# A change to a kernel

A Trainium2 kernel in raw Bass. Each change is traced through the code before it is run; then its result is given, and at the end why.

## The inputs

From the reference program:

~~~python
D_MODEL = 1024
BATCH = 1
SEQ = 512
DEPTH = 1
N_META = 16
BLOCK = 128
MLA_HEADS = 8
QK_NOPE = 64
QK_ROPE = 32
V_HEAD = 64
Q_LORA = 256
KV_LORA = 128
ROPE_THETA = 10000.0
MLA_WIDTH = MLA_HEADS * V_HEAD
CONV_CH = 512
CONV_K = 31
CONV_WIDTH = CONV_CH
MIX_WIDTH = MLA_WIDTH + CONV_WIDTH
IN_COLS = 2 * CONV_CH + Q_LORA + KV_LORA + QK_ROPE
N_KEYS = 128
N_EXPERTS = N_KEYS * N_KEYS
PEER_HEADS = 8
PEER_DK = 128
PEER_DK_HALF = PEER_DK // 2
PEER_TOPK = 16
PEER_CHUNK = 128
NORM_EPS = 1e-6
N_HEADS = 16
HEAD_DIM = 64
ATTN_WIDTH = N_HEADS * HEAD_DIM
KV_LATENT = 128
IDX_HEADS = 8
IDX_DIM = 64
TOPK_MAX = 256
Q_BLOCK = 128
RNN_WIDTH = 1024
RNN_BLOCKS = 16
RNN_BLOCK_DIM = RNN_WIDTH // RNN_BLOCKS
CONV_WIDTH_2 = 4
LRU_C = 8.0
SPLITS = (ATTN_WIDTH, KV_LATENT, IDX_HEADS * IDX_DIM, IDX_DIM, IDX_HEADS, ATTN_WIDTH, RNN_WIDTH, RNN_WIDTH, 2 * D_MODEL)
IN_WIDTH = sum(SPLITS)
_drawn_inputs = setup_inputs
def setup_inputs(seed=0):
    out = dict(first_inputs(seed))
    for name, value in second_inputs(seed + 1).items():
        if name != "x":
            out[name + "_2"] = value
    return out
def setup_inputs(seed=0):
    import zlib
    import numpy as np
    out = dict(_drawn_inputs(seed))
    spreads = {}
    factors = {'g_q': 3.404,
     'g_conv_ln': 2.803,
     'b_conv_ln': 3.157,
     'g_out_attn': 3.22,
     'g_out_conv': 3.092,
     'g_ffn_norm': 5.393,
     'norm_gain_2': 3.874,
     'b_merge_2': 28.15,
     'kv_norm_gain_2': 8.0,
     'idx_ln_gain_2': 5.772,
     'idx_ln_bias_2': 6.702,
     'conv_b_2': 7.345,
     'b_rg_a_2': 64.0,
     'b_rg_x_2': 64.0,
     'final_norm_gain_2': 31.141}
    for name, (base, spread) in spreads.items():
        noise = np.random.default_rng([zlib.crc32(name.encode()), seed]).standard_normal(out[name].shape)
        drawn = base * np.exp(spread * noise) if base else spread * noise
        out[name] = __import__('jax').numpy.asarray(drawn.astype(out[name].dtype))
    for name, factor in factors.items():
        out[name] = (out[name] * factor).astype(out[name].dtype)
    return out
~~~

## The kernel

This version passes the check below. Parts that the changes do not touch are left out, as marked.

~~~python
from contextlib import ExitStack
import numpy as np
import concourse.bass as bass
from concourse import mybir
F32 = mybir.dt.float32
F32R = mybir.dt.float32r
BF16 = mybir.dt.bfloat16
U32 = mybir.dt.uint32
ALU = mybir.AluOpType
ACT = mybir.ActivationFunctionType
AX = mybir.AxisListType
D = 1024
META = 16
S = 512
T = META + S
KT = D // 128
# ... lines 17 to 31 left out
SPILLED = 9
DENSE_AT = (0, 2, 4, 7, 9, 11, 14)
ORDER = []
for _n in range(N_GROUPS):
    _dense = sum(_n > _d for _d in DENSE_AT)
    ORDER.append(SPILLED + _dense if _n in DENSE_AT else _n - _dense)
# ... lines 38 to 43 stand in the diff
PADC = 14
QUADS = 8
HCOLS = 544
# ... lines 47 to 54 left out
def expert_steps():
    for i in range(8):
        yield "U", 0, i
    for n in range(N_GROUPS):
        for m in range(8):
            if n + 1 < N_GROUPS:
                if m == 0:
                    yield "U", n + 1, 0
                if m < 7:
# ... lines 64 to 71 stand in the diff
        if what == "V" or ORDER[n] >= SPILLED:
            crowded = what == "V" and n + 1 < N_GROUPS and ORDER[n + 1] < SPILLED
            cost.append(0 if (what, n) == ("U", 0) else 7 if crowded else 10)
            if (what, n, i) == ("V", N_GROUPS - 2, 3):
# ... lines 76 to 88 left out
        self.count, self.counts, self.planned = 0, {}, False
    def tell(self, *events):
        self.count += self.step
        for event in events:
            self.counts[event] = self.count
        return self.sem, self.step
    def at(self, *event):
        event = event[0] if len(event) == 1 else event
        return self.sem, self.counts[event] if self.planned else 1
class Plan:
    def step(self, *args, **kwargs):
        return self
    wait_ge = then_inc = dma_start = matmul = transpose = activation = copy = mul = sqrt = memset = step
    tensor_tensor = tensor_scalar = scalar_tensor_tensor = tensor_tensor_scan = tensor_reduce = step
    tensor_copy = reciprocal = max = max_index = match_replace = indirect_dma_start = step
# ... lines 104 to 110 stand in the diff
        s = Signal(ctx.enter_context(nc.semaphore(name)), step)
        signals.append(s)
        return s
    def sb(stack, name, shape, dt=F32):
        return stack.enter_context(nc.sbuf_tensor(name, shape, dt))
    banks = [ctx.enter_context(nc.psum_tensor(f"bank{i}", [128, 512], F32)) for i in range(4)]
    wide = [ctx.enter_context(nc.psum_tensor(f"wide{i}", [128, 1024], F32)) for i in range(2)]
    h = sb(ctx, "h", [128, KT, T])
    X = ExitStack()
    XH = sb(X, "XH", [128, KT, T], F32R)
    XL = sb(X, "XL", [128, KT, T], F32R)
    X.close()
    below_XH = sb(ctx, "below_XH", [128, KT, T])
    xtok = below_XH[:, :, 0:FETCH]
    below_XL = sb(ctx, "below_XL", [128, KT, T])
# ... lines 126 to 130 left out
    ident = cst[:, 0:128]
# ... lines 132 to 141 left out
    tmp = [sb(ctx, f"tmp{i}", [128, T]) for i in range(3)]
    sq = [sb(ctx, f"sq{i}", [128, T]) for i in range(2)]
    tmps = tmp + sq
    diag = sb(ctx, "diag", [128, 5, 128])
# ... lines 146 to 148 left out
    hx = [h[:, k, META:T] for k in range(KT)]
# ... lines 150 to 183 left out
    tapw = [PTall[:, 0:1024], Pall[:, 2 * T:2 * T + 1024],
            below_XH[:, :, :].rearrange("p k t -> p (k t)")[:, 2 * T:2 * T + 1024], flat_XL[:, T:T + 1024]]
    A.close()
    P = ExitStack()
    fetched = [sb(P, f"fetched{i}", [128, D]) for i in range(NEARLY)]
# ... lines 189 to 194 stand in the diff
    sv = sb(B, "sv", [128, 16, 16])
    siu = sb(B, "siu", [128, 16, 16], U32)
    sie = sb(B, "sie", [128, 16, 16], U32)
    code = sb(B, "code", [128, 2, 16], U32)
# ... lines 199 to 207 left out
    ijg = sb(B, "ijg", [128, 3, 128])
# ... lines 209 to 213 left out
    gs = [sb(B, f"gs{i}", [128, 128, 32]) for i in range(2)]
# ... lines 215 to 219 left out
    gates = ijg[:, 2, :].rearrange("p (h k) -> p h k", h=8)
    B.close()
    C = ExitStack()
    WTH = [sb(C, f"WTH{i}", [128, 8, REST], F32R) for i in range(2)]
    WTL = [sb(C, f"WTL{i}", [128, 8, REST], F32R) for i in range(2)]
# ... lines 225 to 284 left out
    def sum_of(bank, j, rows=128):
        return bank[0:rows, SUM_COLS * j:SUM_COLS * (j + 1)]
    def sums_of(bank, a, b, rows=128):
# ... lines 288 to 304 left out
    st_a = [signal(f"st_a{i}", 16) for i in range(3)]
    ld_g = [signal(f"ld_g{i}", 16) for i in range(3)]
    ld_a = [signal(f"ld_a{i}", 16) for i in range(5)]
    st_out = signal("st_out", 16)
    w_hi, w_lo, w_lo_dve = signal("w_hi"), signal("w_lo"), signal("w_lo_dve")
    gemm = signal("gemm")
# ... lines 311 to 328 left out
    qp_made, key_mm, routed, gate_exp = signal("qp_made"), signal("key_mm"), signal("routed"), signal("gate_exp")
    ijg_mm, ijg_made = signal("ijg_mm"), signal("ijg_made")
    hot, hot_gate, iota_out = signal("hot"), signal("hot_gate"), signal("iota_out")
    scat_mm, scat_out = signal("scat_mm"), signal("scat_out")
# ... lines 333 to 338 stand in the diff
    idx_out, idx_step, idx_mm = signal("idx_out"), signal("idx_step"), signal("idx_mm")
    relued, summed, topped = signal("relued"), signal("summed"), signal("topped")
# ... lines 341 to 347 left out
        signal(x) for x in ("lat_recip", "lat_norm", "lat_turned", "lat_o", "lat_gated"))
# ... lines 349 to 358 left out
    U_STEPS = [(n, i) for what, n, i in EXPERTS if what == "U"]
    U_AT = {ni: j for j, ni in enumerate(U_STEPS)}
    ROUTE_STEPS = 26
    bank_of = {}
# ... lines 363 to 369 stand in the diff
    def q_of(m):
# ... lines 371 to 377 stand in the diff
        return (w_lo_dve if on_vector(n) else w_lo).at(n)
    def buffer_of(row):
        if row < EARLY_PICKS:
            return row % NEARLY, row - NEARLY if row >= NEARLY else None
        x = row - EARLY_PICKS
        return x % NFETCH, row - NEARLY if x < NEARLY else row - NFETCH if x >= NFETCH else None
    def active(n, i):
        return (bank_of["U", 0, i] if n == 0 else tmps[U_AT[n, i] % 5])[:, 0:REST]
# ... lines 386 to 388 left out
    def tensor(pe):
# ... lines 390 to 402 left out
        def passes(o, s, xh, xl, a, b, x_ready, ks, shift, *told):
            for n, k in enumerate(ks):
                for sig, event in (x_ready(k) if x_ready else ()):
                    pe.wait_ge(*sig.at(event))
                c = (k + shift) * 128
                w1, w2 = wh[s][:, c:c + 128], wl[s][:, c:c + 128]
                x1, x2 = xh[:, k, a:b], xl[:, k, a:b]
                pe.matmul(o, w1, x1, start=n == 0, stop=False)
# ... lines 411 to 417 stand in the diff
            pe.wait_ge(*low_of(n))
# ... lines 419 to 425 stand in the diff
            for j, (a, m) in enumerate(tts):
                mm = pe.matmul(sum_of(bank, col + j, m), src[0:rows, a:a + m], ones[0:rows, 0:SUM_COLS],
                               start=first and j == 0, stop=last, skip_group_check=True)
            mm.then_inc(*sums.tell(name))
        def broadcast(name, n, bank):
            for j, (a, m) in enumerate(token_tiles(n)):
                pe.wait_ge(*spread.at(name, j))
                mm = pe.matmul(bank[:, a:a + m], ones[0:m, :], diag[0:m, j, 0:m], start=True, stop=True)
# ... lines 434 to 441 stand in the diff
        def first_products():
            bs = [[next_bank(("in", i, j), (z_out, ("in", i, j))) for j in range(2)] for i in range(2)]
            for i, k in [(0, 0)] + [(i, k + 1 - i) for k in range(KT - 1) for i in range(2)] + [(1, KT - 1)]:
# ... lines 445 to 504 left out
        def project_q(hd, bank=banks[2], key=2):
# ... lines 506 to 510 left out
        def project_k(pair, half, bank=banks[2], key=2):
# ... lines 512 to 515 left out
        def scores(n):
# ... lines 517 to 525 left out
            for a, b in [(0, min(cols, 512))] + ([(512, cols)] if cols > 512 else []):
                pe.matmul(wb[:, a:b], qb[:, qt * 128:qt * 128 + 128], kb[:, a:b], start=True, stop=False,
                          skip_group_check=True)
                da, db = max(a, d0), min(b, cols)
                mm = pe.matmul(wb[:, da:db], identb[:, :], cmaskb[:, da - d0:db - d0], start=False, stop=True,
                               skip_group_check=True)
            mm.then_inc(*scored.tell(n))
        def turn(n):
            qt = UNITS[n][1]
            P = Pb[n % 4]
# ... lines 536 to 541 left out
        def values(*units):
# ... lines 543 to 550 left out
            for i in range(qt):
                for v, pt, o in two:
                    pe.matmul(o, v[:, 1 + i, :], pt[:, i * 128:i * 128 + 128], start=False, stop=False,
                              skip_group_check=True)
            for n, (v, pt, o) in zip(units, two):
                pe.matmul(o, v[:, 1 + qt, :], pt[:, qt * 128:qt * 128 + 128], start=False, stop=True,
                          skip_group_check=True).then_inc(*valued.tell(n))
# ... lines 558 to 758 left out
        spilled = [0]
        def spill_steps():
            for n in range(SPILLED * 8):
# ... lines 762 to 765 left out
                bank_of["spill", n] = banks[b]
                w1s, w2s = wh[tile[0] % NSPLIT], wl[tile[0] % NSPLIT]
                for k in range(KT):
# ... lines 769 to 778 stand in the diff
                        spilled[0] += 1
                    stepped[0] += 1
                    yield
        stepped, steps_of_spills = [0], spill_steps()
        def spill():
            for _ in range(KT - stepped[0] % KT):
                next(steps_of_spills)
        def ahead(steps):
            while stepped[0] < min(steps, SPILLED * 8 * KT):
                next(steps_of_spills)
        def pick():
            pass
        drive_routing(route, spill, spilled, scatter, pick, ahead)
# ... lines 792 to 809 stand in the diff
        product(FH, FL, *full(("kx",), (idx_step, ("kx",))), x_ready=fresh_ready)
        pe.wait_ge(*h_added.at("rows"))
# ... lines 812 to 822 left out
        bank = next_bank("wx", (idx_out, ("wx",)))
# ... lines 824 to 828 left out
        bank = next_bank("mean", (idx_step, "centred"))
# ... lines 830 to 910 left out
        for what in ("q", "ga"):
# ... lines 912 to 966 left out
        def values2(n):
# ... lines 968 to 974 left out
            for i in range(qt + 1):
                mm = pe.matmul(o, ckv[:, i, :], ePT[n % 3][:, i * 128:i * 128 + 128], start=i == 0, stop=i == qt,
                               skip_group_check=True)
            mm.then_inc(*lat_mm.tell(("v", n)))
        def out_head(hd):
# ... lines 980 to 983 left out
            pe.matmul(PAIR[b0:b0 + 64, :], uv[:, hd, :], tmp[hd % 2][:, 0:512], start=True, stop=True,
                      skip_group_check=True).then_inc(*lat_mm.tell(("o", hd)))
# ... lines 986 to 1055 left out
        for m in range(5):
            product(mixed_high, mixed_low, *full(("out2", m), (h_added, ("out2", m))),
                    x_ready=mix2_ready if m == 0 else None)
# ... lines 1059 to 1076 left out
    def drive_routing(route, spill, spilled, scatter, pick, ahead=None):
        for tt in range(2):
# ... lines 1079 to 1088 left out
                pass
        picks = 10
# ... lines 1091 to 1112 stand in the diff
        tile = [0]
        def split_hi(n):
# ... lines 1115 to 1117 left out
            if n >= NSPLIT:
                act.wait_ge(*gemm.at("tile", n - NSPLIT))
            act.copy(wh[n % NSPLIT][:, :], wraw[n % NRAW][:, :]).then_inc(*w_hi.tell(n))
# ... lines 1121 to 1210 left out
        def soften(n):
# ... lines 1212 to 1215 left out
            act.activation(Pb[n % 4][:, 0:cols], wide[n % 2][:, 0:cols], ACT.Exp, bias=mx[n % 6][:, 0:1],
                           accum_out=mx[n % 6][:, 1:2]).then_inc(*softened.tell(n))
# ... lines 1218 to 1337 left out
        def scatter(t0):
            blk = t0 // 32
            def gate(q):
# ... lines 1341 to 1344 left out
            now = t0 // 4
# ... lines 1346 to 1348 left out
            for q in range(now, now + 2):
                act.wait_ge(*scat_mm.at(q))
                if blk > 1:
                    act.wait_ge(*st_g[blk % 2].at(blk - 2))
# ... lines 1353 to 1358 left out
        spilled = [0]
        def spill():
            n = spilled[0]
            spilled[0] += 1
            stream()
# ... lines 1364 to 1370 stand in the diff
            early[0] += 1
        drive_routing(route, spill, spilled, scatter, pick)
        for half in range(2):
            act.wait_ge(*routed.at(3, "replaced", half))
        act.copy(wide[0][:, :].rearrange("p (k d) -> p k d", k=KT), xtok).then_inc(*xtok_out.tell("psum"))
        act.wait_ge(*scat_mm.at(REST // 4 - 1))
        def final_squares(m):
            act.wait_ge(*h_added.at("V", N_GROUPS - 1, m))
# ... lines 1379 to 1386 left out
        made, product_no = [early[0]], [0]
        def picks_after():
            for _ in range(PICKS_AT[product_no[0]]):
# ... lines 1390 to 1402 stand in the diff
                if ORDER[n] >= SPILLED:
                    stream()
# ... lines 1405 to 1411 stand in the diff
                    weigh_hi(n, x)
                if ORDER[n] >= SPILLED:
                    picks_after()
                continue
            if i == 7 or n + 1 == N_GROUPS or ORDER[n + 1] >= SPILLED:
# ... lines 1417 to 1424 stand in the diff
                if i == 7:
                    warm_sqrt()
# ... lines 1427 to 1431 left out
        def high_parts(*ks):
            for k in ks:
                act.wait_ge(*scaled.at("two", k))
                act.copy(XH[:, k, 0:512], tmps[k % 5][:, 0:512]).then_inc(*x_hi.tell(("two", k)))
# ... lines 1436 to 1607 left out
    def vector(dve):
        def inverse_of(name, n, slot, after=None):
# ... lines 1610 to 1618 left out
        def diagonals(name, n, slot, after=None, ones_at=ident, factor=None):
# ... lines 1620 to 1634 left out
        def minus_high(lo, src, hi):
            return dve.tensor_tensor(lo, src, hi.bitcast(F32), ALU.subtract)
# ... lines 1637 to 1869 left out
            dve.tensor_tensor(qp[:, k, :], bank_of["qp", k][:, :], rb[:, 0:512], ALU.mult).then_inc(*qp_made.tell(k))
# ... lines 1871 to 1876 left out
        def route(tt):
# ... lines 1878 to 1947 left out
            dve.scalar_tensor_tensor(selq[:, 2, :], sf, 72.0, selq[:, 0, :], ALU.is_ge,
                                     ALU.mult).then_inc(*routed.tell((tt, "in last row")))
            dve.wait_ge(*routed.at(tt, "in last row"))
            dve.scalar_tensor_tensor(selu[:, 0, :], selq[:, 1, :], 128.0, selq[:, 2, :], ALU.max,
                                     ALU.add).then_inc(*routed.tell((tt, "code of a")))
# ... lines 1953 to 1957 left out
            dve.tensor_tensor(selu[:, 1, :], selq[:, 0, :], selq[:, 1, :],
                              ALU.add).then_inc(*routed.tell((tt, "chosen")))
            si4 = sie[:, :, :].rearrange("p (h q) a -> p h q a", q=2)
            if tt == 1:
# ... lines 1962 to 1967 stand in the diff
            for q in range(2):
                if q:
                    dve.wait_ge(*routed.at(tt, "index", 0))
# ... lines 1971 to 1978 left out
                dve.tensor_reduce(ijg[:, q, :], coded.rearrange("p (k a) -> p k a", a=16), AX.X,
                                  ALU.min).then_inc(*routed.tell((tt, "index", q)))
# ... lines 1981 to 1986 left out
            if tt == 0:
                dve.tensor_tensor(egate.rearrange("p (h k) -> p h k", h=8), gates,
                                  sm[:, 1, :].unsqueeze(2).to_broadcast([128, 8, 16]),
                                  ALU.mult).then_inc(*routed.tell((0, "gates")))
                dve.scalar_tensor_tensor(eidx, ijg[:, 0, :], 128.0, ijg[:, 1, :], ALU.mult,
                                         ALU.add).then_inc(*routed.tell((0, "experts")))
                return
            dve.tensor_tensor(gates, gates, sm[:, 1, :].unsqueeze(2).to_broadcast([128, 8, 16]),
                              ALU.mult).then_inc(*routed.tell((tt, "gates")))
            yield
# ... lines 1997 to 2007 stand in the diff
                    for x in range(2):
                        dve.tensor_tensor(hots[3][x], iota_psum.unsqueeze(1).to_broadcast([128, 4, 128]),
# ... lines 2010 to 2015 stand in the diff
        def spill():
            spilled[0] += 1
        made = [0]
        def pick():
# ... lines 2020 to 2032 stand in the diff
            if what == "u":
                if s == 0:
                    dve.wait_ge(*xtok_out.at("sbuf"))
                if s == EARLY_PICKS:
                    dve.wait_ge(*xtok_out.at("psum"))
                row3 = flat.rearrange("p (k d) -> p k d", k=KT)
# ... lines 2039 to 2044 stand in the diff
                                  ALU.mult).then_inc(*picked.tell(("v", 0)))
            else:
                dve.wait_ge(*picked.at("v", s - 1))
                dve.scalar_tensor_tensor(wide[1][:, :], flat, eweight[:, s:s + 1], wide[1][:, :], ALU.mult,
                                         ALU.add).then_inc(*picked.tell(("v", s)))
        drive_routing(route, spill, spilled, scatter, pick)
        product_no = [0]
# ... lines 2052 to 2057 left out
        for what, n, i in EXPERTS:
            if what == "U":
# ... lines 2060 to 2065 left out
                if ORDER[n] < SPILLED:
                    dve.wait_ge(*ld_a[j % 5].at(j))
                else:
                    dve.wait_ge(*gelued.at(n, i))
                if i == 0:
                    dve.wait_ge(*ld_g[n % 2].at(n))
                if n == 0 and i == 4:
                    dve.wait_ge(*ld_g[2].at("rest"))
# ... lines 2074 to 2080 stand in the diff
            split_lo(W_EXP + product_no[0] + 2)
            if n == N_GROUPS - 1 and i > 0:
                scaled_lo(FL[:, i - 1, :], hx[i - 1], gg[:, i - 1:i], FH[:, i - 1, :], i - 1, "fresh")
            if n == N_GROUPS - 1 and i > 1:
# ... lines 2085 to 2097 stand in the diff
        dve.tensor_scalar(st[:, 2, 0:4], sums_of(wide[0], 0, 4), 1.0 / D, EPS, ALU.mult,
                          ALU.add).then_inc(*mean.tell(("fin", 0)))
        dve.tensor_scalar(st[:, 0, 0:4], sums_of(wide[0], 4, 8), 1.0 / D, None, ALU.mult).then_inc(*mean.tell(("part", 0)))
        dve.wait_ge(*mean.at("part", 0))
        dve.scalar_tensor_tensor(st[:, 0, 0:4], st[:, 2, 0:4], EPS, st[:, 0, 0:4], ALU.mult,
                                 ALU.add).then_inc(*mean.tell(("fin2", 0)))
# ... lines 2104 to 2306 left out
        def out_tokens(x, *groups):
            dve.wait_ge(*bcast.at("end", x))
            for a, b in groups:
                tokens = h[:, a:b, META + 256 * x:META + 256 * x + 256]
# ... lines 2311 to 2323 left out
    def gpsimd(pool):
        tile = [0]
        def minus_high(lo, src, hi):
            return pool.tensor_tensor(lo, src, hi.bitcast(F32), ALU.subtract)
# ... lines 2328 to 2395 left out
        def splits_of(name, tiles, a=0):
            for k in range(KT):
                if k in tiles:
                    stream()
                if k % 3 != 1:
                    pool.wait_ge(*x_hi.at(name, k))
                    minus_high(XL[:, k, a:512], tmps[k % 5][:, a:512],
                               XH[:, k, a:512]).then_inc(*x_lo_pool.tell((name, k)))
# ... lines 2404 to 2408 left out
        def scatter(t0):
            pass
        spilled = [0]
        def spill():
            spilled[0] += 1
            stream()
            if spilled[0] == 14:
                fetch(NEARLY)
        rows, made = [0], [0]
        def fetch(upto):
            while rows[0] < min(upto, len(ROWS)):
                row = rows[0]
                what, s = ROWS[row]
                buf, before = buffer_of(row)
                if row == EARLY_PICKS + NEARLY:
                    pool.wait_ge(*scat_mm.at(REST // 4 - 1))
                    for i in range(2):
                        pool.wait_ge(*st_g[i].at(BLOCKS - 2 + i))
                if row == 0:
# ... lines 2428 to 2435 stand in the diff
            made[0] += 1
            fetch(min(made[0] + 3, EARLY_PICKS))
        drive_routing(route, spill, spilled, scatter, pick)
        product_no = [0]
        for what, n, i in EXPERTS:
            if what == "V" or ORDER[n] >= SPILLED:
# ... lines 2442 to 2448 stand in the diff
        stream(2)
        splits_of("two", (2, 5))
        stream(2)
        stream()
        for c in range(8):
            stream(2 if c < 7 else 1)
            pool.wait_ge(*hg_hi.at(c))
            minus_high(hgl[:, c, :], grs[c % 2][:, 0:512], hgh[:, c, :]).then_inc(*hg_lo.tell(c))
            stream()
        stream(8 + 24)
        for c in range(7):
            pool.wait_ge(*x_hi.at("og", c))
            minus_high(XL[:, c, 0:512], gated_of(c), XH[:, c, 0:512]).then_inc(*x_lo_pool.tell(("og", c)))
        stream(8)
        stream(8)
    def sync(sp):
# ... lines 2465 to 2493 left out
        def shift(c):
# ... lines 2495 to 2501 left out
            if c == 3:
                sp.wait_ge(*gemm.at("tile", W_OUT - 1))
# ... lines 2504 to 2512 left out
        sp.wait_ge(*gemm.at("out", 0, 0))
        sp.dma_start(ky[:, :, :], keys).then_inc(*ld_ky.tell("ky"))
        stream(4 + 8)
# ... lines 2516 to 2522 stand in the diff
                sp.dma_start(gdram[:, blk, :, :], gs[blk % 2][:, :, :]).then_inc(*st_g[blk % 2].tell(blk))
        spilled = [0]
        def spill():
            n = spilled[0]
# ... lines 2527 to 2533 stand in the diff
        def load_group(n):
            for a, b, sem, event in ((0, 4, ld_g[0], 0), (4, 8, ld_g[2], "rest")) if n == 0 else ((0, 8, ld_g[n % 2], n),):
                i0 = ORDER[n] * 8
                if n > 1:
                    sp.wait_ge(*gated.at(n - 2, 7))
                sp.dma_start(gr[n % 2][:, :, a * 32:b * 32], gdram[:, :, i0 + a:i0 + b, :].rearrange(
                    "p b i t -> p b (i t)")).then_inc(*sem.tell(event))
        loaded = [0]
        for what, n, i in EXPERTS:
# ... lines 2543 to 2545 left out
            if (n, i) == (0, 2):
                for x in range(2):
                    sp.wait_ge(*st_g[x].at(BLOCKS - 2 + x))
                for x in range(SPILLED * 8 - 3, SPILLED * 8):
                    sp.wait_ge(*st_a[x % 3].at(x))
                load_group(0)
            while loaded[0] < len(SPILL_STEPS) and SPILL_STEPS[loaded[0]] <= U_AT[n, i] + 3:
                j = SPILL_STEPS[loaded[0]]
# ... lines 2554 to 2560 stand in the diff
            if i == (3 if n == 0 else 0) and n + 1 < N_GROUPS:
                load_group(n + 1)
        stream(3)
        sp.wait_ge(*bcast.at("fin2"))
        sp.dma_start(uv[:, :, :], w_uv).then_inc(*ld_uv.tell("uv"))
        sp.dma_start(rg[:, :, :, :], w_rg).then_inc(*ld_rg.tell("rg"))
        stream(3 + 24 + 8)
        sp.wait_ge(*masked.at(3))
        sp.dma_start(uk[:, :, :], w_uk).then_inc(*ld_uk.tell("uk"))
        stream(40)
        for x in range(2):
            for a, b in OUT_GROUPS[x]:
                sp.wait_ge(*h_added.at("y", a, x))
# ... lines 2574 to 2611 left out
def layouts(a):
# ... lines 2613 to 2618 left out
    first = [w_in[:, 1024:1280], w_in[:, 1280:1408], rope]
# ... lines 2620 to 2623 left out
    U = a["peer_u"][0].reshape(128, 128, 8, 128).transpose(0, 3, 2, 1).reshape(16, 8, 128, 1024)
    V = a["peer_v"][0].reshape(16, 8, 128, 8, 128).transpose(0, 3, 2, 1, 4).reshape(16, 8, 128, 1024)
    parts += [U[i] for i in range(SPILLED)]
    for what, n, i in expert_steps():
# ... lines 2628 to 2687 left out
~~~

## The check

Each version is built for the chip and then run in the instruction-level simulator with its race detector on. The run must end, and the outputs must be finite and agree with the reference within bounds. A version can fail by a data race, a semaphore race, a deadlock, NaN or inf, wrong values, a read of memory that it has not written, or a refusal by the build. The simulator fills memory that was never written with NaN and refuses most reads of bytes that still belong to an earlier tile. The race detector takes semaphore waits and drains, with what follows from them, as order. Queue order serves between TensorE's matmuls and transposes, except in the row-tile case below; on another engine it does not order a compute instruction's write after an earlier compute instruction's read, whatever the distance. It also counts as data races, when nothing orders them, two engines on one PSUM bank and 32-partition quadrant, reads included; two matmuls from different row tiles of one tiling mode into one bank and quadrant; and two Pool instructions in which different Q7 cores both read or both write the same 16 partitions, the cores being counted from each operand's start partition. A wait on an engine's compute instruction covers its earlier compute instructions. Most reads of SBUF or PSUM bytes last written under another tensor's name are refused, padding included.

## Change 1, to the kernel above

~~~diff
--- before.py
+++ after.py
@@ -38,6 +38,8 @@
 FETCH = 128
 REST = S - FETCH
 BLOCKS = REST // 32
+EXTRA = 8
+SHARED = 128 // EXTRA
 EARLY_PICKS, LEAD, NEARLY, NFETCH = 42, 4, 3, 6
 NCAND = 80
 NRAW, NSPLIT = 4, 3
@@ -64,8 +66,10 @@
                     yield "U", n + 1, m + 1
             yield "V", n, m
 def fetch_picks():
-    picks = [("u", s) for s in range(128)] + [("gelu", 0), ("gate", 0)] + [("v", s) for s in range(128)]
-    return picks
+    late = [("v", s) for s in range(128)]
+    extra = [("u2", s) for s in range(EXTRA)]
+    picks = [("u", s) for s in range(128)] + [("gelu", 0), ("tokens", 0), ("gate", 0)] + late[0:8] + extra
+    return picks + [("gelu2", 0)] + late[8:12] + [("gate2", 0)] + late[12:] + [("v2", s) for s in range(EXTRA)]
 def fetch_schedule():
     cost, last = [], 0
     for what, n, i in expert_steps():
@@ -104,7 +108,8 @@
 def build_program(nc, hT, wstream, gains, consts, trig, w_uq, w_ukv, keys, w_uk, w_uv, w_rg, u_rows, v_rows, out):
     gdram = nc.dram_tensor("g_scratch", (128, BLOCKS, 128, 32), F32, kind="Internal").ap()
     hdram = nc.dram_tensor("hc_scratch", (4, 128, HCOLS), F32, kind="Internal").ap()
-    adram = nc.dram_tensor("a_scratch", (128, SPILLED * 8, REST), F32, kind="Internal").ap()
+    adram = nc.dram_tensor("a_scratch", (128, SPILLED * 8, REST - EXTRA), F32, kind="Internal").ap()
+    edram = nc.dram_tensor("e_scratch", (EXTRA, SHARED, 3, EXTRA), F32, kind="Internal").ap()
     ctx = ExitStack()
     signals = []
     def signal(name, step=1):
@@ -189,6 +194,10 @@
     iota_psum = wide[1][:, 0:128]
     eidx = diag[:, 0, :].bitcast(U32)
     egate, eact, eweight = diag[:, 1, :], diag[:, 2, :], diag[:, 3, :]
+    shared = diag[:, 4, 0:3 * EXTRA]
+    eidx2, eact2, eweight2, token_of = (diag[:, 4, (3 + x) * EXTRA:(4 + x) * EXTRA] for x in range(4))
+    eidx2 = eidx2.bitcast(U32)
+    sums2 = below_XL[:, :, 0:FETCH]
     B = ExitStack()
     ky = sb(B, "ky", [128, 8, 128])
     qp = sb(B, "qp", [128, 8, 512])
@@ -333,6 +342,7 @@
     gelued = signal("gelued")
     gated, wt_hi, wt_lo = signal("gated"), signal("wt_hi"), signal("wt_lo")
     xtok_mm, xtok_out = signal("xtok_mm"), signal("xtok_out")
+    st_e, ld_e = signal("st_e", 16), signal("ld_e", 16)
     ld_row = [signal(f"ld_row{i}", 16) for i in range(NFETCH)]
     picked, row_gelu, row_sum_out, row_sum_mm = (
         signal(x) for x in ("picked", "row_gelu", "row_sum_out", "row_sum_mm"))
@@ -363,7 +373,9 @@
     lam = gn[:, GCOL["lam"]:GCOL["lam"] + 8]
     PICKS = fetch_picks()
     PICKS_AT = fetch_schedule()
-    ROWS = [what for what in PICKS if what[0] in ("u", "v")]
+    ROWED = ("u", "v", "u2", "v2")
+    ROWS = [what for what in PICKS if what[0] in ROWED]
+    TOKENS_AT = next(x for x in range(len(PICKS_AT)) if sum(PICKS_AT[:x + 1]) > PICKS.index(("tokens", 0)) - EARLY_PICKS) + 2
     SPILL_STEPS = [j for j, (n, i) in enumerate(U_STEPS) if ORDER[n] < SPILLED]
     def qlr_of(hd):
         return qT[:, hd // 2 - 1 + hd % 2, :] if hd // 2 % 2 else qlr[hd % 2][:, :]
@@ -371,7 +383,7 @@
         return sq[0][:, 0:512] if m == 0 else rb[:, 0:512] if m == 1 else qT[:, m, :]
     def hots_at(t0):
         q = t0 // 4
-        return list(range(q if q == 0 else q + 2, min(q + 4, REST // 4)))
+        return list(range(q if q == EXTRA // 4 else q + 2, min(q + 4, REST // 4)))
     def on_vector(n):
         return n < 3 or W_EXP + 10 <= n < W_IDX and n % 2 == 1
     def low_of(n):
@@ -411,7 +423,7 @@
                 pe.matmul(o, w1, x2, start=False, stop=False)
                 m = pe.matmul(o, w2, x1, start=False, stop=n == len(ks) - 1)
             m.then_inc(*gemm.tell(*told))
-        def product(xh, xl, chunks, names, freed, x_ready=None):
+        def product(xh, xl, chunks, names, freed, x_ready=None, at=0):
             n = tile[0]
             tile[0] += 1
             pe.wait_ge(*w_hi.at(n))
@@ -419,7 +431,7 @@
             bs = [next_bank(name, *f) for name, f in zip(names, freed)]
             for j, ((a, b), bank) in enumerate(zip(chunks, bs)):
                 end = [("tile", n)] if j == len(chunks) - 1 else []
-                passes(bank[:, 0:b - a], n % NSPLIT, xh, xl, a, b, x_ready if j == 0 else None, range(KT), 0,
+                passes(bank[:, at:at + b - a], n % NSPLIT, xh, xl, a, b, x_ready if j == 0 else None, range(KT), 0,
                        names[j], *end)
         def ones_sums(src, n, bank, col, first, name, rows=128, last=False):
             tts = token_tiles(n)
@@ -434,8 +446,8 @@
             mm.then_inc(*bcast.tell(name))
         FULL = [(0, 512)]
         full = lambda name, *freed: (FULL, [name], [freed])
-        later = lambda name, *freed: ([(FETCH, S)], [name], [freed])
-        weighted = lambda name, *freed: ([(0, REST)], [name], [freed])
+        later = lambda name, *freed: ([(FETCH + EXTRA, S)], [name], [freed])
+        weighted = lambda name, *freed: ([(EXTRA, REST)], [name], [freed])
         halves_of = lambda name, *freed: (CH, [(*name, 0), (*name, 1)], [[(s, (*e, j)) for s, e in freed] for j in (0, 1)])
         def first_ready(k):
             return (x_hi, ("in", k)), (x_lo_dve, ("in", k))
@@ -769,10 +781,10 @@
                     if n == 0:
                         for sig, event in ffn_ready(k):
                             pe.wait_ge(*sig.at(event))
-                    o, c = banks[b][:, 0:REST], k * 128
-                    pe.matmul(o, w1s[:, c:c + 128], XH[:, k, FETCH:S], start=k == 0, stop=False)
-                    pe.matmul(o, w1s[:, c:c + 128], XL[:, k, FETCH:S], start=False, stop=False)
-                    mm = pe.matmul(o, w2s[:, c:c + 128], XH[:, k, FETCH:S], start=False, stop=k == KT - 1)
+                    o, c = banks[b][:, EXTRA:REST], k * 128
+                    pe.matmul(o, w1s[:, c:c + 128], XH[:, k, FETCH + EXTRA:S], start=k == 0, stop=False)
+                    pe.matmul(o, w1s[:, c:c + 128], XL[:, k, FETCH + EXTRA:S], start=False, stop=False)
+                    mm = pe.matmul(o, w2s[:, c:c + 128], XH[:, k, FETCH + EXTRA:S], start=False, stop=k == KT - 1)
                     if k == KT - 1:
                         mm.then_inc(*gemm.tell(("spill", n), ("tile", tile[0])))
                         tile[0] += 1
@@ -792,18 +804,30 @@
         ring[0] += -ring[0] % 4
         def wt_ready(n):
             return lambda i: ((wt_hi, (n, i)), (wt_lo, (n, i)))
+        product_no = [0]
         for what, n, i in EXPERTS:
             if what == "U":
-                if ORDER[n] >= SPILLED:
-                    product(XH, XL, *later(("U", n, i), (wt_lo if n == 0 else gelued, (n, i))))
+                if ORDER[n] < SPILLED:
+                    continue
+                product(XH, XL, *later(("U", n, i), (wt_lo if n == 0 else gelued, (n, i))), at=EXTRA)
             else:
                 product(WTH[n % 2], WTL[n % 2], *weighted(("V", n, i), (h_added, ("V", n, i))),
-                        x_ready=wt_ready(n) if i == 0 else None)
+                        x_ready=wt_ready(n) if i == 0 else None, at=EXTRA)
+            if product_no[0] == TOKENS_AT:
+                pe.wait_ge(*picked.at("tokens", 0))
+                for k in range(KT):
+                    mm = pe.transpose(wide[0][:, k * 128:k * 128 + 128], xtok[:, k, :], ident)
+                mm.then_inc(*xtok_mm.tell("extra"))
+            product_no[0] += 1
+            if what == "V":
                 if (n, i) == (N_GROUPS - 2, 6):
                     pe.wait_ge(*row_sum_out.at("sbuf"))
                     pe.wait_ge(*picked.at("u", 127))
                     for k in range(KT):
-                        mm = pe.transpose(wide[0][:, k * 128:k * 128 + 128], xtok[:, k, :], ident)
+                        pe.transpose(wide[0][:, k * 128:k * 128 + 128], xtok[:, k, :], ident)
+                    for k in range(KT):
+                        mm = pe.matmul(wide[1][:, k * EXTRA:k * EXTRA + EXTRA], sums2[:, k, :], token_of, start=True,
+                                       stop=True, skip_group_check=True)
                     mm.then_inc(*row_sum_mm.tell("all"))
         def fresh_ready(k):
             return (x_hi, ("fresh", k)), (x_lo_dve, ("fresh", k))
@@ -1091,22 +1115,24 @@
         for tt in range(1, 4):
             steps = route(tt + 1) if tt < 3 else iter(())
             done = 0
-            for n in range(16):
+            begin = EXTRA // 8 if tt == 1 else 0
+            for n in range(begin, 16):
                 base, count = ((30, 15), (45, 14), (59, 13))[tt - 1]
+                now, whole = n + 1 - begin, 16 - begin
                 if n == 15:
                     if ahead:
-                        ahead(KT * base + KT * count * 31 // 32)
+                        ahead(KT * base + KT * count * (2 * whole - 1) // (2 * whole))
                     for _ in steps:
                         pass
-                while spilled[0] < base + count * (n + 1) // 16:
+                while spilled[0] < base + count * now // whole:
                     spill()
                 if ahead:
-                    ahead(KT * base + KT * count * (n + 1) // 16)
+                    ahead(KT * base + KT * count * now // whole)
                 scatter((tt - 1) * 128 + n * 8)
-                while picks < (10, 18, 26)[tt - 1] + (8, 8, 16)[tt - 1] * (n + 1) // 16:
+                while picks < (10, 18, 26)[tt - 1] + (8, 8, 16)[tt - 1] * now // whole:
                     pick()
                     picks += 1
-                while done < ROUTE_STEPS * (n + 1) // 15:
+                while done < ROUTE_STEPS * now // (whole - 1):
                     next(steps, None)
                     done += 1
     def scalar(act):
@@ -1364,7 +1390,7 @@
             act.wait_ge(*gemm.at("spill", n))
             if n > 2:
                 act.wait_ge(*st_a[n % 3].at(n - 3))
-            act.activation(tmp[n % 3][:, 0:REST], bank_of["spill", n][:, 0:REST],
+            act.activation(tmp[n % 3][:, EXTRA:REST], bank_of["spill", n][:, EXTRA:REST],
                            ACT.Gelu).then_inc(*gelued.tell(("spill", n)))
         early = [0]
         def pick():
@@ -1390,13 +1416,16 @@
                 if PICKS[made[0]][0] == "gelu":
                     act.wait_ge(*picked.at("u", 127))
                     act.activation(eweight, eact, ACT.Gelu).then_inc(*row_gelu.tell("all"))
+                if PICKS[made[0]][0] == "gelu2":
+                    act.wait_ge(*picked.at("u2", EXTRA - 1))
+                    act.activation(eweight2, eact2, ACT.Gelu).then_inc(*row_gelu.tell("extra"))
                 made[0] += 1
             product_no[0] += 1
         def weigh_hi(n, i):
             act.wait_ge(*gated.at(n, i))
             if n > 1:
                 act.wait_ge(*gemm.at("V", n - 2, 7))
-            act.copy(WTH[n % 2][:, i, :], active(n, i)).then_inc(*wt_hi.tell((n, i)))
+            act.copy(WTH[n % 2][:, i, EXTRA:], active(n, i)[:, EXTRA:]).then_inc(*wt_hi.tell((n, i)))
         for what, n, i in EXPERTS:
             j = U_AT.get((n, i))
             if what == "U":
@@ -1405,7 +1434,8 @@
                     act.wait_ge(*gemm.at("U", n, i))
                     if n > 0:
                         act.wait_ge(*wt_lo.at(*U_STEPS[j - 5]))
-                    act.activation(active(n, i), bank_of["U", n, i][:, 0:REST], ACT.Gelu).then_inc(*gelued.tell((n, i)))
+                    act.activation(active(n, i)[:, EXTRA:], bank_of["U", n, i][:, EXTRA:REST],
+                                   ACT.Gelu).then_inc(*gelued.tell((n, i)))
                 elif i > 0:
                     stream()
                 for x in ((), (), (0,), (1,), (2, 3), (4,), (5,), (6, 7))[i] if n == 0 else (i,):
@@ -1417,8 +1447,9 @@
                 stream()
             picks_after()
             if (n, i) == (N_GROUPS - 2, 5):
-                act.wait_ge(*picked.at("v", 127))
-                act.copy(xtok, wide[1][:, :].rearrange("p (k d) -> p k d", k=KT)).then_inc(*row_sum_out.tell("sbuf"))
+                act.wait_ge(*picked.at("v2", EXTRA - 1))
+                act.copy(xtok, wide[1][:, :].rearrange("p (k d) -> p k d", k=KT))
+                act.copy(sums2, wide[0][:, :].rearrange("p (k d) -> p k d", k=KT)).then_inc(*row_sum_out.tell("sbuf"))
                 act.wait_ge(*row_sum_out.at("sbuf"))
                 identity("second")
             if n == N_GROUPS - 1 and i > 0:
@@ -1962,6 +1993,8 @@
                 dve.wait_ge(*routed.at(0, "experts"))
             if tt > 1:
                 dve.wait_ge(*ijg_mm.at(tt - 1))
+            if tt == 2:
+                dve.wait_ge(*st_e.at(2))
             dve.tensor_tensor(gates, tv[:, :, :], tv[:, :, 0:1].to_broadcast([128, 8, 16]),
                               ALU.subtract).then_inc(*routed.tell((tt, "shifted")))
             dve.wait_ge(*routed.at(tt, "chosen"))
@@ -1997,11 +2030,11 @@
             yield
         def scatter(t0):
             for q in hots_at(t0):
-                if q == 0:
+                if q == EXTRA // 4:
                     dve.wait_ge(*iota_out.at("psum"))
-                if q % 32 == 0:
+                if q == EXTRA // 4 or q % 32 == 0:
                     dve.wait_ge(*ijg_made.at(1 + q // 32))
-                if q > 3:
+                if q > 3 + EXTRA // 4:
                     dve.wait_ge(*scat_mm.at(q - 4))
                 places = ijgT[:, 0:2, 4 * q:4 * q + 4].unsqueeze(3)
                 if q % 4 == 3:
@@ -2010,6 +2043,12 @@
                                           places[:, x].to_broadcast([128, 4, 128]),
                                           ALU.is_equal).then_inc(*hot.tell((q, x), q))
                 else:
+                    if q == 33:
+                        dve.wait_ge(*ld_e.at("all"))
+                        dve.scalar_tensor_tensor(eidx2, shared[:, 0:EXTRA], 128.0, shared[:, EXTRA:2 * EXTRA], ALU.mult,
+                                                 ALU.add).then_inc(*routed.tell((1, "experts")))
+                        dve.tensor_reduce(token_of, ident.rearrange("p (t a) -> p t a", a=SHARED), AX.X,
+                                          ALU.add).then_inc(*routed.tell((1, "token")))
                     dve.tensor_tensor(hots[q % 4][2], iota_psum.unsqueeze(1).unsqueeze(1).to_broadcast([128, 2, 4, 128]),
                                       places.to_broadcast([128, 2, 4, 128]), ALU.is_equal).then_inc(*hot.tell(q))
         spilled = [0]
@@ -2020,13 +2059,24 @@
             what, s = PICKS[made[0]]
             early = made[0] < EARLY_PICKS
             made[0] += 1
-            if what == "gelu":
+            if what in ("gelu", "gelu2"):
+                return
+            if what == "tokens":
+                dve.wait_ge(*xtok_out.at("psum"))
+                dve.tensor_tensor(*(x[:, :, a:a + w].rearrange("p k (t a) -> p k t a", a=n).to_broadcast(
+                    [128, KT, EXTRA, SHARED]) for x, a, w, n in
+                    ((below_XH, 0, FETCH, SHARED), (XH, FETCH, EXTRA, 1), (XL, FETCH, EXTRA, 1))),
+                    ALU.add).then_inc(*picked.tell(("tokens", 0)))
+                return
+            if what == "gate2":
+                dve.wait_ge(*row_gelu.at("extra"))
+                dve.tensor_tensor(eweight2, eweight2, shared[:, 2 * EXTRA:], ALU.mult).then_inc(*picked.tell("weights2"))
                 return
             if what == "gate":
                 dve.wait_ge(*row_gelu.at("all"))
                 dve.tensor_tensor(eweight, eweight, egate, ALU.mult).then_inc(*picked.tell("weights"))
                 return
-            row = s + (128 if what == "v" else 0)
+            row = ROWS.index((what, s))
             buf = buffer_of(row)[0]
             dve.wait_ge(*ld_row[buf].at(row))
             flat = fetched[buf][:, :]
@@ -2039,6 +2089,18 @@
                 tokens = xtok if early else wide[0][:, :].rearrange("p (k d) -> p k d", k=KT)
                 dve.scalar_tensor_tensor(row3, row3, 1.0, tokens, ALU.mult, ALU.mult,
                                          accum_out=eact[:, s:s + 1]).then_inc(*picked.tell(("u", s)))
+            elif what == "u2":
+                if s == 0:
+                    dve.wait_ge(*xtok_mm.at("extra"))
+                dve.scalar_tensor_tensor(flat, flat, 1.0, wide[0][:, :], ALU.mult, ALU.mult,
+                                         accum_out=eact2[:, s:s + 1]).then_inc(*picked.tell(("u2", s)))
+            elif what == "v2" and s == 0:
+                dve.wait_ge(*picked.at("weights2"))
+                dve.tensor_scalar(wide[0][:, :], flat, eweight2[:, 0:1], None, ALU.mult).then_inc(*picked.tell(("v2", 0)))
+            elif what == "v2":
+                dve.wait_ge(*picked.at("v2", s - 1))
+                dve.scalar_tensor_tensor(wide[0][:, :], flat, eweight2[:, s:s + 1], wide[0][:, :], ALU.mult,
+                                         ALU.add).then_inc(*picked.tell(("v2", s)))
             elif s == 0:
                 dve.wait_ge(*picked.at("weights"))
                 dve.tensor_scalar(wide[1][:, :], flat, eweight[:, 0:1], None,
@@ -2074,7 +2136,8 @@
                 dve.tensor_tensor(u, u, gr[n % 2][:, :, i * 32:i * 32 + 32], ALU.mult).then_inc(*gated.tell((n, i)))
                 for x in ([i - 1] if n == 0 and 0 < i else []) + ([i] if n > 0 or i == 7 else []):
                     dve.wait_ge(*wt_hi.at(n, x))
-                    minus_high(WTL[n % 2][:, x, :], active(n, x), WTH[n % 2][:, x, :]).then_inc(*wt_lo.tell((n, x)))
+                    minus_high(WTL[n % 2][:, x, EXTRA:], active(n, x)[:, EXTRA:],
+                               WTH[n % 2][:, x, EXTRA:]).then_inc(*wt_lo.tell((n, x)))
                 if ORDER[n] >= SPILLED and n > 0:
                     picks_after()
                 continue
@@ -2085,13 +2148,15 @@
                 add_square(tmp[0][:, 0:512], sq[0][:, 0:512], "fin", i - 1)
                 add_square(tmp[1][:, 0:512], sq[1][:, 0:512], "fin2", i - 1)
             dve.wait_ge(*gemm.at("V", n, i))
-            dve.tensor_tensor(hx[i][:, FETCH:S], bank_of["V", n, i][:, 0:REST], hx[i][:, FETCH:S],
+            dve.tensor_tensor(hx[i][:, FETCH + EXTRA:S], bank_of["V", n, i][:, EXTRA:REST], hx[i][:, FETCH + EXTRA:S],
                               ALU.add).then_inc(*h_added.tell(("V", n, i)))
             picks_after()
             if (n, i) == (N_GROUPS - 2, 7):
                 dve.wait_ge(*row_sum_mm.at("all"))
                 first = h[:, :, META:META + FETCH]
-                dve.tensor_tensor(first, wide[0][:, :].rearrange("p (k t) -> p k t", k=KT), first,
+                dve.tensor_tensor(first, wide[0][:, :].rearrange("p (k t) -> p k t", k=KT), first, ALU.add)
+                next_ones = h[:, :, META + FETCH:META + FETCH + EXTRA]
+                dve.tensor_tensor(next_ones, wide[1][:, 0:KT * EXTRA].rearrange("p (k t) -> p k t", k=KT), next_ones,
                                   ALU.add).then_inc(*h_added.tell("rows"))
         scaled_lo(FL[:, 7, :], hx[7], gg[:, 7:8], FH[:, 7, :], 7, "fresh")
         dve.wait_ge(*sums.at("fin2"))
@@ -2428,8 +2493,11 @@
                     pool.wait_ge(*routed.at(0, "experts"))
                 if before is not None:
                     pool.wait_ge(*picked.at(*ROWS[before]))
-                pool.indirect_dma_start(fetched[buf][:, :], None, u_rows if what == "u" else v_rows,
-                                        bass.IndirectOffsetOnAxis(ap=eidx[:, s:s + 1], axis=0)).then_inc(
+                if (what, s) == ("u2", 0):
+                    pool.wait_ge(*routed.at(1, "experts"))
+                pool.indirect_dma_start(fetched[buf][:, :], None, u_rows if what in ("u", "u2") else v_rows,
+                                        bass.IndirectOffsetOnAxis(ap=(eidx if what in ("u", "v") else eidx2)[:, s:s + 1],
+                                                                  axis=0)).then_inc(
                                             *ld_row[buf].tell(row))
                 rows[0] += 1
         def pick():
@@ -2442,7 +2510,7 @@
                 stream()
                 for _ in range(PICKS_AT[product_no[0]]):
                     made[0] += 1
-                    fetch(sum(p[0] in ("u", "v") for p in PICKS[:made[0] + LEAD]))
+                    fetch(sum(p[0] in ROWED for p in PICKS[:made[0] + LEAD]))
                 if (what, n, i) == ("U", 0, 4):
                     fetch(EARLY_PICKS + LEAD)
                 product_no[0] += 1
@@ -2516,7 +2584,15 @@
         def route(tt):
             for _ in range(25):
                 yield
+            if tt == 1:
+                sp.wait_ge(*routed.at(1, "gates"))
+                for c in range(3):
+                    sp.dma_start(edram[:, :, c, :],
+                                 ijg[0:EXTRA, c, :].rearrange("t (a s) -> t a s", a=SHARED)).then_inc(*st_e.tell(c))
         def scatter(t0):
+            if t0 == 64:
+                sp.wait_ge(*st_e.at(2))
+                sp.dma_start(shared, edram.rearrange("t a c s -> (t a) (c s)")).then_inc(*ld_e.tell("all"))
             if t0 % 32 == 24:
                 blk = t0 // 32
                 sp.wait_ge(*scat_out.at(t0 // 4 + 1))
@@ -2527,7 +2603,7 @@
             spilled[0] += 1
             stream()
             sp.wait_ge(*gelued.at("spill", n))
-            sp.dma_start(adram[:, n, :], tmp[n % 3][:, 0:REST]).then_inc(*st_a[n % 3].tell(n))
+            sp.dma_start(adram[:, n, :], tmp[n % 3][:, EXTRA:REST]).then_inc(*st_a[n % 3].tell(n))
         def pick():
             pass
         drive_routing(route, spill, spilled, scatter, pick)
@@ -2554,7 +2630,7 @@
                 if j > 12:
                     sp.wait_ge(*wt_hi.at(*U_STEPS[j - 5]))
                     sp.wait_ge(*wt_lo.at(*U_STEPS[j - 5]))
-                sp.dma_start(tmps[j % 5][:, 0:REST], adram[:, loaded[0], :]).then_inc(*ld_a[j % 5].tell(j))
+                sp.dma_start(tmps[j % 5][:, EXTRA:REST], adram[:, loaded[0], :]).then_inc(*ld_a[j % 5].tell(j))
                 loaded[0] += 1
             if ORDER[n] >= SPILLED:
                 stream()
~~~

### Trace

1. The diff, hunk by hunk.
- Constants: EXTRA = 8, SHARED = 16.
- fetch_picks gains "tokens", "u2", "gelu2", "gate2", "v2".
- adram narrows to 376 columns; edram (8,16,3,8) is new.
- diag[:,4,0:56] is carved into shared, eidx2, eact2, eweight2, token_of; sums2 views below_XL. Signals st_e and ld_e are new.
- hots_at starts at q = 2.
- product takes `at`, and the expert calls write their bank from column 8; later is (136,512), weighted is (8,384). Spill matmuls do the same.
- PE gains transposes into wide[0] and eight matmuls into wide[1].
- drive_routing skips n = 0 of tt = 1.
- Scalar writes columns 8: of tmp, active and WTH, and adds a second Gelu and a copy into sums2.
- Vector gains the st_e wait, the q tests, the new picks, narrower WTL and h adds.
- GpSimd gathers the extra rows. Sync stores and loads edram, and moves columns 8:384 of the spills.

2. Token index hand-over. Sync waits `routed.at(1, "gates")`, the last write into ijg for tt = 1, which covers the earlier index writes. It stores ijg[0:8, c, :] as [8,16,8], three DMAs, st_e reaching 48. Can a partial count pass? Every wait uses st_e.at(2) = 48, the sum of all three, so only full completion meets it. Each DMA keeps partitions in dim 0. The reload to shared is [128,24]: partition 16t+a gets the 3x8 numbers of token t, share a.

3. Is ijg overwritten too soon? For tt = 2, `dve.wait_ge(*st_e.at(2))` stands before the write of gates and the index reductions. Closed.

4. Load of shared: Sync issues it at t0 = 64. Vector waits `ld_e.at("all")` at q = 33. hots_at gives q+2 and q+3, so q = 33 comes with now = 30, t0 = 120, after 64. 33 % 4 = 1, so the else branch is taken and eidx2 and token_of are written. GpSimd waits `routed.at(1, "experts")` before u2 row 0. These signals close the order.

5. hots_at by hand. tt = 1 starts at n = 1, t0 = 8, now = 2: 2,3,4,5. Next t0 = 16, now = 4: 6,7. Last t0 = 376, now = 94: range(96,96), empty. Slots q % 4: 2,3,0,1, then 6 takes slot 2 after scat_mm.at(2). `q > 3 + 2` begins at 6, whose event exists. No slot is reused unguarded, and events 0 and 1 are not named here. The PE scatter lines and Scalar's gate are left out.

6. Picks on Vector. "tokens" waits for xtok_out "psum", then writes xtok as XH+XL columns 128..135, each repeated 16 times; the source columns are disjoint from the output. PE waits picked "tokens", which covers all u picks before it, so overwriting wide[0] is ordered. u2 waits xtok_mm "extra". v2 0 writes wide[0] after weights2, which rests on the Gelu, which rests on u2 7: the old tokens are finished with. Each accumulation waits on the last. One PSUM input per instruction holds.

7. Sums at the end. Scalar waits v2 7, copies wide[1] to xtok and wide[0] to sums2; the increment on the second covers the first. PE waits it, transposes into wide[0], and multiplies sums2 by token_of into wide[1][:,0:64]. token_of sums ident over groups of 16, so it has a one at p//16; the product adds the 16 partial rows of each token. Vector adds the 8 columns to h at META+128. No order is missing.

8. Narrowed dense path. WTH and WTL columns 0:8 are not written, and `weighted` reads 8:384 only. The banks' columns 0:8 are not read by the h add, which takes EXTRA:REST. adram is 376 wide and both DMAs carry 376. The shapes agree.

9. Gate matrix block 0. Which instruction writes gs[0] for tokens 0..7 of the rest? gs is `sb(B, f"gs{i}", [128, 128, 32])`, the last axis being the token within the block. Scalar's scatter handles `for q in range(now, now + 2)`, four tokens a q. Before the change now began at 0; with `begin = EXTRA // 8` = 1 for tt = 1 the first call is t0 = 8, now = 2. So q = 0 and 1, tokens 0..7, are never produced by PE nor evacuated. Calls t0 = 8, 16, 24 fill q = 2..7, tokens 8..31.

10. Who reads those columns? Sync at t0 = 24, `t0 % 32 == 24`, blk = 0, issues `sp.dma_start(gdram[:, blk, :, :], gs[blk % 2][:, :, :])`. The slice is the whole tile, all 32 columns, unchanged by the diff. Its wait `scat_out.at(7)` orders the writes of q up to 7, but none covers columns 0..7. gs[0] gets those columns only at blk = 2 (t0 = 64), after this DMA. No hunk adds a memset or narrows the DMA. The evacuation body is left out, but the two-q loop and `scat_out.at(t0 // 4 + 1)` show per-q delivery.

11. What is in the bytes? gs lies in stack B, allocated after A was closed, so its bytes are either never written or last written under another name. Either way the check refuses the read. Further on, load_group would bring columns 0..7 of block 0 into gr, and `dve.tensor_tensor(u, u, gr[n % 2][...])` would multiply by them if u spans the full active tile; u's definition is left out. That comes later than the store.

12. Deadlock on the new Sync wait: its gates come from Vector's route(1), which precedes the scatter phase, and Vector's q = 33 wait follows the Sync load in program order. No cycle is visible; PE's wait at TOKENS_AT is two products after the schedule reaches "tokens".

13. Weighing: ordering of the new picks, semaphores and PSUM reuse closes on printed waits. The store of gs[0] whole, with eight token columns that nothing writes, is met on every schedule and early, at t0 = 24. The forecast is a refused read of unwritten bytes; NaN in gr is the second possibility, if the store were let through.

Verdict before the run: it reads memory that it has not written, or goes out of bounds (chance of passing: 20 in 100).

### Result

The version read memory that it had not written, or went out of bounds.

~~~text
RuntimeError: Attempt to read data for sbuf tensor gs0 (id: 80) accessed memory that's potentially conflicting with
  - GH (line 120, 
~~~

## Trying a fix

Steps 9 to 11 found it: sbuf tensor gs0 (id: 80) is gs[0], whose store reads token columns 0 to 7 over bytes of GH, the entry naming line 120, where the text is cut. A fill before that store also gives the later gr loads zeros.

~~~diff
--- before.py
+++ after.py
@@ -1375,4 +1375,6 @@
             for q in range(now, now + 2):
                 act.wait_ge(*scat_mm.at(q))
+                if q == EXTRA // 4:
+                    act.mul(gs[0][:, :, 0:EXTRA], ident.unsqueeze(2).to_broadcast([128, 128, EXTRA]), 0.0)
                 if blk > 1:
                     act.wait_ge(*st_g[blk % 2].at(blk - 2))
~~~

The fill runs on Scalar after `scat_mm.at(2)` and before q = 7, so Sync's wait on `scat_out.at(7)` covers it, and gdram and gr receive zeros in those columns. It needs no space and no count. The risks are an unprinted guard of the old bytes, the state of ident, and stale columns 0 to 7 under u. The order seems inherited from the first evacuation, so a pass is more likely than not. Chance of passing: 72 in 100.

The patched version passed the check.

The run confirms that `gs[0]` is wholly written under its own name before the first store, and that no race, deadlock or wrong value follows. It was not run on a chip. The patch cures the read, adds no wait and gives up no part of the change. Its order against earlier users of those bytes rests on left-out lines, as the forecast admits with "seems inherited". The printed code shows no second place to mend.

## Why change 1 failed

A store reads each byte of its source slice, whether or not a later reader needs it, and the check refuses bytes last written under another tensor's name. Before the change the call t0 = 0 covered columns 0 to 7 with q = 0 and 1, so the whole-tile store was sound.

On a chip no result would suffer, by the code. The stale columns reach `gr` and multiply columns 0 to 7 of `u`, but `WTH` and `WTL` take `[EXTRA:]`, `weighted` reads 8 to 384, and `h` adds `EXTRA:REST`. This was not run.

The trace in hindsight. The forecast was right, by the right cause. Step 11 left open whether the bytes were unwritten or another tensor's; the message settles it as another tensor's. It also left `u` open, though a `gr` slice has 12 blocks of 32, or 384 columns, so `u` covers all.

Step 12 is loose in "follows the Sync load in program order": that holds only in the sequence of the shared `drive_routing`, t0 = 64 before t0 = 120. Vector and Sync have separate queues, and `ld_e.at("all")` gives the order.

Step 9 rested partly on left-out scatter bodies. The NaN named in step 13 was not run; the patched version zeroes those columns of `gs[0]` before the store.

To carry over. When a loop that fills a tile starts later, check every whole-tile store or read of it that stayed unchanged, and ask who writes the skipped columns under that tensor's name.
